# A change to a kernel

A Trainium2 kernel in raw Bass. Each change is traced through the code before it is run; then its result is given, and at the end why.

## The inputs

From the reference program:

~~~python
D_MODEL = 1024
BATCH = 1
SEQ = 1024
DEPTH = 2
CTX_LEN = 256
GRID_W = 64
N_MIXERS = 2
NA_HEADS = 16
NA_HEAD_DIM = D_MODEL // NA_HEADS
NA_WIN_ROWS = 8
NA_WIN_COLS = 16
DIFF_HEADS = 8
DIFF_HEAD_DIM = D_MODEL // (2 * DIFF_HEADS)
ROPE_THETA = 10000.0
Q_BLOCK = 128
N_EXPERTS = 16
N_GROUPS = 4
EXPERTS_PER_GROUP = N_EXPERTS // N_GROUPS
TOP_K = 2
D_EXPERT = 1024
N_MOD = 6
NORM_EPS = 1e-6
N_NA_LAYERS = (DEPTH + 1) // 2
N_DIFF_LAYERS = DEPTH // 2
kernel_name = "hybrid_natten_diffattn_grouped_moe_dit"
_drawn_inputs = setup_inputs
def setup_inputs(seed: int = 0) -> dict:
    key = jax.random.key(seed)
    ks = jax.random.split(key, 19)
    d = D_MODEL
    inv = d ** -0.5
    def normal(k, shape, std):
        return jax.random.normal(k, shape, jnp.float32) * std
    return {
        "x": normal(ks[0], (BATCH, SEQ, d), 1.0),
        "c": normal(ks[1], (BATCH, d), 1.0),
        "ctx": normal(ks[2], (BATCH, CTX_LEN, d), 1.0),
        "c_ctx": normal(ks[3], (d,), 1.0),
        "mod_w": normal(ks[4], (DEPTH, d, N_MOD * d), 0.5 * inv),
        "mod_b": normal(ks[5], (DEPTH, N_MOD * d), 0.02),
        "norm_mix": 1.0 + normal(ks[6], (DEPTH, d), 0.02),
        "norm_ffn": 1.0 + normal(ks[7], (DEPTH, d), 0.02),
        "w_qkv": normal(ks[8], (DEPTH, d, 3 * d), inv),
        "w_o": normal(ks[9], (DEPTH, d, d), inv),
        "na_rpb": normal(ks[10], (N_NA_LAYERS, NA_HEADS, 2 * NA_WIN_ROWS - 1, 2 * NA_WIN_COLS - 1), 0.1),
        "diff_lambda": normal(ks[11], (N_DIFF_LAYERS, 4, DIFF_HEAD_DIM), 0.1),
        "diff_subln": 1.0 + normal(ks[12], (N_DIFF_LAYERS, 2 * DIFF_HEAD_DIM), 0.02),
        "router_w": normal(ks[13], (d, N_EXPERTS), inv),
        "router_b": normal(ks[14], (N_EXPERTS,), 0.01),
        "expert_w_gate": normal(ks[15], (DEPTH, N_EXPERTS, d, D_EXPERT), inv),
        "expert_w_up": normal(ks[16], (DEPTH, N_EXPERTS, d, D_EXPERT), inv),
        "expert_w_down": normal(ks[17], (DEPTH, N_EXPERTS, D_EXPERT, d), D_EXPERT ** -0.5),
        "final_norm": 1.0 + normal(ks[18], (d,), 0.02),
    }
def setup_inputs(seed=0):
    import zlib
    import numpy as np
    out = dict(_drawn_inputs(seed))
    spreads = {}
    factors = {'norm_mix': 3.398, 'na_rpb': 4.908, 'diff_subln': 8.0, 'final_norm': 2.908}
    for name, (base, spread) in spreads.items():
        noise = np.random.default_rng([zlib.crc32(name.encode()), seed]).standard_normal(out[name].shape)
        drawn = base * np.exp(spread * noise) if base else spread * noise
        out[name] = jnp.asarray(drawn.astype(out[name].dtype))
    for name, factor in factors.items():
        out[name] = (out[name] * factor).astype(out[name].dtype)
    return out
~~~

## The kernel

This version passes the check below. Parts that the changes do not touch are left out, as marked.

~~~python
import math
from contextlib import ExitStack
from dataclasses import dataclass
import concourse.bass as bass
import numpy as np
from concourse import mybir
F32 = mybir.dt.float32
I32 = mybir.dt.int32
ACT = mybir.ActivationFunctionType
ALU = mybir.AluOpType
AX = mybir.AxisListType
P = 128
D = 1024
KD = D // P
SEQ, CTX = 1024, 256
LT, CT = SEQ // P, CTX // P
NT = LT + CT
NTOK = SEQ + CTX
GRID_W = 64
HALF = 512
NMOD = 6
NE, NG, EPG = 16, 4, 4
# ... lines 23 to 27 left out
WIN_ROWS, WIN_COLS = 8, 16
GRID_H = SEQ // GRID_W
BLOCK_W = P // GRID_H
NEAR = 3 * P
# ... lines 32 to 43 stand in the diff
SLOT0 = tuple([n * P for n in b] for b in BLOCKS0)
RESTS = tuple(2 * TILES[l] * P // REST[l] + NE for l in range(2))
SLOTS = tuple(SLOT0[l][FIXED] + (RESTS[l] + 1) * P for l in range(2))
NBLOCKS = tuple(n // P for n in SLOTS)
ROOM_MAX = max(max(r) for r in ROOMS)
ROOM0 = max(r[0] for r in ITEMS)
LAM_INIT = 0.8 - 0.6 * math.exp(-0.3 * (2 - 1))
C_ID, C_TRI, C_ONE, C_PERM = 0, 128, 256, 384
# ... lines 52 to 63 left out
def shape_constants():
# ... lines 65 to 73 left out
    rows = (kr[None] >= start[:, None]) & (kr[None] < start[:, None] + WIN_ROWS)
# ... lines 75 to 77 left out
    both = rows[:, None, :, None] & cols.reshape(P, 3, 1, BLOCK_W)
# ... lines 79 to 107 left out
    def __init__(self, eng, sem, base=0):
        self.eng, self.sem, self.base, self.n = eng, sem, base, 0
    def then(self, ins):
        ins.then_inc(self.sem, 1)
        self.n += 1
        self.eng.wait_ge(self.sem, self.base + self.n)
# ... lines 114 to 121 left out
def build(nc, a):
    out = a["out"]
    dram = lambda name, shape, dt=F32: nc.dram_tensor(name, shape, dt, kind="Internal").ap()
# ... lines 125 to 129 left out
    ys = dram("slot_out", [-(-max(SLOTS) // P) * P, D])
# ... lines 131 to 139 left out
    def sem(c, name):
        handle = nc.alloc_semaphore(name=unique(name))
        if name not in software:
            stage_sems.append(handle)
        return handle
    with top:
        con = sb(top, "con", [P, C_ALL])
        rows = sb(top, "rows", [P, 4, D])
# ... lines 148 to 153 left out
        ps = top.enter_context(nc.psum_tensor("ps", [P, 8 * HALF], F32))
        bank = lambda n, c0=0, c1=HALF: ps[:, n * HALF + c0:n * HALF + c1]
        ident = con[:, C_ID:C_ID + P]
# ... lines 157 to 161 left out
        QUART = 32
        UNIT = 4 * HALF
        cq = sb(top, "c_columns", [P, KD, QUART])
        def unit_rows(eng, tile, l, u, done, store):
            for q in range(4):
                flat = slice(u * UNIT + q * HALF, u * UNIT + (q + 1) * HALF)
                part = tile[q * QUART:q * QUART + 2, :]
# ... lines 169 to 250 left out
        def mix_norm(l, source, hT, wq, w_in):
            T = NT
            with ExitStack() as c:
# ... lines 254 to 269 left out
                at = lambda u, lag: 0 <= u - lag < T
# ... lines 271 to 375 left out
        def ffn_norm(l, rw, oT, wo, wo_in, wq):
# ... lines 377 to 380 left out
            with ExitStack() as c:
# ... lines 382 to 397 left out
                s_rows, s_y, s_g, s_x, s_ss, s_rstd, s_sc, s_h, s_tr, s_eva, s_evd, s_rt, s_lp, s_rw, s_ps = (sem(c, n) for n in (
# ... lines 399 to 401 left out
                s_st = [sem(c, f"h_stored{n}") for n in range(2)]
# ... lines 403 to 426 left out
                def _(pe):
                    def product(n, left, right):
                        for k in range(HK):
                            m = nc.tensor.matmul(bank(n % 3), left[:, k, :], right[:, k, :], start=k == 0, stop=k == HK - 1)
                        m.then_inc(s_y, 1)
# ... lines 432 to 463 left out
                    def transposes(t):
                        pe.wait_ge(s_h, t + 2 if t == LAST else t + 1)
                        if t >= 2:
                            pe.wait_ge(s_eva, t - 1)
                            pe.wait_ge(s_evd, t - 1)
                        for k in range(KD):
                            m = nc.tensor.transpose(bank(tbank(t) + k // 4, (k % 4) * P, (k % 4 + 1) * P), hr[:, t % 2, k * P:(k + 1) * P], ident)
                            if k % 4 == 3:
                                m.then_inc(s_tr, 1)
# ... lines 473 to 648 left out
                def _(pool):
                    def added(p, n):
                        t, side = ((2 * p, low), (2 * p, high), (2 * p + 1, high), (2 * p + 1, low))[n]
# ... lines 652 to 685 left out
        def neighbourhood(hT, oT, wo_in, wq, w_in):
            with ExitStack() as c:
# ... lines 688 to 698 left out
                T_INT, T_EDGE, T_ALL = 0, NEAR + CTX, 2 * (NEAR + CTX)
# ... lines 700 to 704 left out
                NPIECE, RING = 4 * len(UNITS), 3
                ring = oT[:, 2 * NTOK:2 * NTOK + RING * UNIT].rearrange("p (s n) -> p s n", s=RING)
# ... lines 707 to 730 left out
                N_INT, N_LAT = 6, LT
# ... lines 732 to 738 left out
                def table(i):
                    t = order[i]
                    at = T_INT if i < N_INT else T_EDGE + P if t == 0 else T_EDGE - CTX if t == LT - 1 else T_INT + NEAR
# ... lines 742 to 890 left out
                def _(pe):
# ... lines 892 to 919 left out
                    def product(g, n):
                        d = 7 * (g - STR0) + 1
                        if n == 0:
                            pe.wait_ge(s_v, g * 3)
                            pe.wait_ge(s_sw, g - STR0 + 1)
                            left, right = wq[:, 0, 0:HK, :], hT[:, 0:HK, lo]
                        elif n == 1:
                            pe.wait_ge(s_ta, 3 * (g - STR0) + 1)
                            left, right = wq[:, 0, HK:KD, :], hT[:, HK:KD, lo]
                        elif n == 2:
                            pe.wait_ge(s_td, d + 1)
                            pe.wait_ge(s_S4, 4 * (g - STR0) + 4)
                            left, right = ssum[1], tsum[1]
                        elif n == 3:
                            pe.wait_ge(s_td, d + 2)
                            left, right = ssum[0], tsum[0]
                        elif n == 4:
                            pe.wait_ge(s_td, d + 3)
                            left, right = ssum[3], hT[:, HK:KD, hi]
                        elif n == 5:
                            pe.wait_ge(s_td, d + 4)
                            left, right = ssum[2], tsum[2]
                        else:
                            pe.wait_ge(s_td, d + 6)
                            left, right = wq[:, 1, HK:KD, :], tsum[3]
                        for k in range(HK):
                            m = nc.tensor.matmul(bank(PROJ), left[:, k, :], right[:, k, :], start=k == 0, stop=k == HK - 1)
                        m.then_inc(s_pr, 1)
# ... lines 948 to 976 left out
                    def transposes(g, i, first=False):
                        n = len(near_keys(order[i]))
                        for h in range(2):
                            pe.wait_ge(s_nm, g * 2 * NS + 2 * i + h + 1)
                            for k in range(min(n, 4)):
                                m = nc.tensor.transpose(PT(h)[:, k * P:(k + 1) * P], pb[:, i % 2, h, k * P:(k + 1) * P], ident)
                            m.then_inc(s_T, 1)
                        if n > 4:
                            if not first or i:
                                pe.wait_ge(s_oT, g * NS + i)
                            for h in range(2):
                                m = nc.tensor.transpose(FIFTH[:, h, :], pb[:, i % 2, h, 4 * P:5 * P], ident)
                            m.then_inc(s_T, 1)
# ... lines 990 to 1068 left out
                def _(dve):
# ... lines 1070 to 1099 left out
                    def biased(g, i):
                        w = len(near_keys(order[i])) * P
                        if i == 0:
                            dve.wait_ge(s_tab, g * 4 + 3)
                        if i == N_INT:
                            dve.wait_ge(s_tab, g * 4 + 5)
                        for h in range(2):
                            dve.wait_ge(s_S, g * 2 * NS + 2 * i + h + 1)
                            nc.vector.tensor_tensor_reduce(out=pb[:, i % 2, h, 0:w], in0=S(h, 0, w), in1=tb[:, h, table(i)], scale=1.0, scalar=NEG,
                                                           op0=ALU.add, op1=ALU.max, accum_out=mx[:, h:h + 1]).then_inc(s_pre, 1)
                        dve.wait_ge(s_pre, g * 2 * NS + 2 * i + 2)
                        nc.vector.tensor_scalar(nmx[:, :], mx[:, :], -1.0, None, ALU.mult).then_inc(s_max, 1)
                    def normalised(g, i):
                        w = len(near_keys(order[i])) * P
                        dve.wait_ge(s_exp, g * 2 * NS + 2 * i + 2)
                        nc.vector.reciprocal(rl[:, :], ls[:, :]).then_inc(s_rl, 1)
                        dve.wait_ge(s_rl, g * NS + i + 1)
                        for h in range(2):
                            nc.vector.tensor_scalar(pb[:, i % 2, h, 0:w], pb[:, i % 2, h, 0:w], rl[:, h:h + 1], None, ALU.mult).then_inc(s_nm, 1)
# ... lines 1119 to 1137 left out
                    def group(g, par, last=False):
                        for i in range(NS):
                            output(g, i)
                            if i + 2 < NS or not last:
                                biased(g + (i + 2) // NS, (i + 2) % NS)
                                normalised(g + (i + 2) // NS, (i + 2) % NS)
# ... lines 1144 to 1146 left out
                                summed(g + 1, 1 - par, i)
                            if g * NS + i < NPIECE:
                                add_piece(g * NS + i)
# ... lines 1150 to 1159 stand in the diff
                def _(act):
                    def take(par, z, b):
                        kind, c0, w = z
# ... lines 1163 to 1219 left out
        def differential(hT, oT, wo_in, wq, w_in):
            with ExitStack() as c:
# ... lines 1222 to 1260 left out
                NM, NQK, NROT, NC = len(chunks), 5, 4, 6
# ... lines 1262 to 1386 left out
                    def transposes(g, t, r):
                        if r == 0:
                            pe.wait_ge(s_dif, g * LT + t + 1)
                        i0, i1 = rounds[r]
                        for i in range(i0, i1):
                            mm = nc.tensor.transpose(bank(TB(r), (i - i0) * P, (i - i0 + 1) * P), maps(g, t)[0][:, i * P:(i + 1) * P], ident)
                        mm.then_inc(s_T, 1)
# ... lines 1394 to 1545 left out
                def _(dve):
# ... lines 1547 to 1581 left out
                    def maxima(g, t, which=(0, 1, 2)):
                        at = (g * LT + t) * NC
# ... lines 1584 to 1662 left out
        def load_piece(sp, l, ring, p_in, e, q):
            part = lambda n: a[n].rearrange("l e d f -> (l e d) f")[bass.ds((e + l * NE) * D, D), :].rearrange("(k p) f -> p k f", p=P)
            if q < 4:
                sp.dma_start(ring[:, q, :, 0:256], part("expert_w_gate")[:, :, q * 256:(q + 1) * 256]).then_inc(p_in[q], 16)
                sp.dma_start(ring[:, q, :, 256:512], part("expert_w_up")[:, :, q * 256:(q + 1) * 256]).then_inc(p_in[q], 16)
            else:
                sp.dma_start(ring[:, q], part("expert_w_down")[:, :, (q - 4) * HALF:(q - 3) * HALF]).then_inc(p_in[q], 16)
        def experts(l, ring, p_in, token, gate, xg, s_xg):
            FB = D // P
            CM = ROOM_MAX
            F = FIRST[l]
            LASTB = BLOCKS0[l][FIXED - 1]
            NB = -(-CM // P)
            def fixed(j):
                if isinstance(j, Behind):
                    return F + j.k
                return j if isinstance(j, int) and j < F else None
# ... lines 1680 to 1685 stand in the diff
            rows_of = lambda m: [(n * P, min(m, (n + 1) * P)) for n in range(-(-m // P))]
            blocks = lambda j: rows_of(room(j))
            rounds = lambda m: KD // 2 if m <= 256 else KD
            per_round = lambda j: KD // rounds(room(j))
            by_rows = lambda j: room(j) <= P
            def before(amounts, rest):
                total = [sum(amounts[:n]) for n in range(FIXED + 1)]
                def at(j):
                    if isinstance(j, Behind):
                        return j.n * rest + (total[F + j.k] - F * rest)
                    return total[j] if isinstance(j, int) and j <= F else j * rest + (total[F] - F * rest)
# ... lines 1697 to 1704 stand in the diff
            turned = before(ahead([rounds(m) for m in ITEMS[l]], KD // 2), KD // 2)
            turned_back = lambda j: sum(0 if m <= P else KD for m in ITEMS[l][:fixed(j)])
            yrows = lambda j: sum(0 if m <= P else 2 for m in ITEMS[l][:fixed(j)])
            LAST_STEPS = 8
            with ExitStack() as c:
                idx = sb(c, "item_tokens", [P, 1], I32)
                own = sb(c, "item_gate", [P, 2, 1])
                xT = sb(c, "item_xT", [P, KD, CM])
                aT = sb(c, "item_aT", [P, FB, CM])
                sg = sb(c, "item_silu", [P, 2, CM])
                yT = sb(c, "item_yT", [P, 2, CM])
                yr = sb(c, "item_y", [P, NB, D])
                s_ix, s_own, s_part, s_xt, s_xT, s_gu, s_sg, s_a, s_y, s_yT, s_yt, s_yr, s_st, s_go = (sem(c, n) for n in (
                    "item_tokens_set", "item_gate_set", "y_part", "x_transposed", "xT_ready", "gate_up", "silu_done", "hidden_ready",
                    "down_ready", "yT_ready", "y_transposed", "y_rows", "y_stored", "waited"))
# ... lines 1720 to 1726 stand in the diff
                    flat = lambda q, r: ring[:, q, :, :].rearrange("p k f -> p (k f)")[:, r * D:(r + 1) * D]
                    pair = ((x[:, LT, :], x[:, LT + 1, :]), (yr[:, 1, :], yr[:, 2, :]), (xg[:, 1, :], xg[:, 2, :]),
                            (flat(0, 0), flat(0, 1)), (flat(0, 2), flat(0, 3)), (flat(1, 0), flat(1, 1)), (flat(1, 2), flat(1, 3)),
# ... lines 1730 to 1733 left out
                    same = aT[:, 0, P:2 * P]
                    final_row = rows[:, 1, :]
                    s_pair = [sem(c, f"y_in{n}") for n in range(LT)]
                    (s_zero, s_zs, s_nr, s_xb, s_bx, s_bxT, s_zc, s_id, s_sum, s_x, s_ss, s_rs, s_h, s_xs, s_out, s_back, s_my, s_zz,
                     s_zss, s_zo, s_fin, s_pz, s_zy) = (sem(c, n) for n in (
# ... lines 1739 to 1743 left out
                NB_ALL = NBLOCKS[l]
# ... lines 1745 to 1766 left out
                spread = 2 * T * 2 * NB_ALL
                at_blk = (yr[:, :, :].rearrange("p b d -> p (b d)")[:, 0:spread] if l == 0 else r("at_block", spread)).rearrange(
                    "p (n w b) -> p n w b", w=2, b=NB_ALL)
                blk = table[:, 0:2 * T].rearrange("p (i t) -> p i t", i=2)
                past = table[:, 2 * T:4 * T]
# ... lines 1772 to 1778 stand in the diff
                block = c.enter_context(nc.Block())
                gub = lambda j, b, w: bank((b % 2) * 2 + w, 0, room(j))
                yb = lambda j, d: bank(4 + d % 2, 0, room(j))
# ... lines 1782 to 1785 left out
                def _(dve):
                    if OLD:
                        dve.sem_inc(s_hid, 2 * OLD)
# ... lines 1789 to 1914 left out
                    def item_tables():
# ... lines 1916 to 1922 left out
                        if F < FIXED:
                            ch.then(v.tensor_copy(table[:, 64 - BEHIND:64], order[:, F:FIXED]))
                        CH_TABLE[0] = ch.n
                    def tables():
# ... lines 1927 to 1929 left out
                        ch.then(v.tensor_copy(gate[:, 0, :], GX))
                        CH_GATE[0] = ch.n
                        if l == 0:
                            ch.then(v.tensor_copy(gate[:, 1, :], GC))
# ... lines 1934 to 1939 stand in the diff
                        for r in range(KD // m):
                            dve.wait_ge(s_xt, turned(j) + r + 5)
                            nc.vector.tensor_copy(xT[:, r * m:(r + 1) * m, 0:room(j)],
                                                  xtb(r)[:, 0:m * 256 if m > 1 else room(j)].rearrange("p (k c) -> p k c", k=m)[:, :, 0:room(j)]).then_inc(s_xT, 1)
                    def gates(j, b, n, r):
                        if fixed(j) is not None:
                            return gate[0:r, n, first_block(j) + b:first_block(j) + b + 1]
                        return own[0:r, n, :]
                    def mixed_rows(j):
                        for b, (r0, r1) in enumerate(blocks(j)):
                            r = r1 - r0
                            nc.vector.tensor_scalar(yr[0:r, b, :], rows[0:r, 0, :], gates(j, b, 0, r), None, ALU.mult).then_inc(s_part, 1)
# ... lines 1952 to 1964 left out
                    def narrow_item(j):
                        if not isinstance(j, int):
                            dve.wait_ge(s_yr, j * 2)
                            nc.vector.tensor_copy(own[:, 0:1, :], gate[:, 1:2, bass.ds(first_block(j), 1)]).then_inc(s_own, 1)
                        def hidden_columns(n):
                            dve.wait_ge(s_ht, 2 * OLD + narrows(j) * 2 + n + 1)
                            nc.vector.tensor_copy(aT[:, 4 * n:4 * n + 4, 0:NARROW].rearrange("p (h i) c -> p h i c", i=2),
                                                  hidb(n).rearrange("p (i h c) -> p h i c", i=2, h=2)).then_inc(s_a, 4)
                        for n in range(2):
                            dve.wait_ge(s_sg, j * 8 + 4 * n + 4)
                            nc.vector.tensor_tensor(yT[:, n, 0:2 * P], sg[:, n, 0:2 * P], bank(2 * n, 2 * P, 4 * P), ALU.mult).then_inc(s_hid, 1)
# ... lines 1976 to 1981 left out
                        dve.wait_ge(s_st, OLD_ST + stored(j))
                        dve.wait_ge(s_y, j * 8 + 16)
                        for h in range(2):
                            part = slice(h * NARROW, (h + 1) * NARROW)
                            own_gate = gate[part, 1, first_block(j):first_block(j) + 1] if isinstance(j, int) else own[part, 0, :]
                            nc.vector.scalar_tensor_tensor(out=yr[part, 0, 0:HALF], in0=bank(4)[part], scalar=own_gate,
                                                           in1=rows[part, 0, h * HALF:(h + 1) * HALF], op0=ALU.mult, op1=ALU.mult).then_inc(s_yr, 1)
                    def last_tokens():
# ... lines 1990 to 1995 left out
                        ch.then(v.tensor_copy(at_z[:, 1:3], at_zi[:, 0:2]))
                        ch.then(v.scalar_tensor_tensor(out=at_z[:, 3:4], in0=at_z[:, 1:2], scalar=float(GRID_W - BLOCK_W), in1=at_z[:, 0:1],
                                                       op0=ALU.mult, op1=ALU.add))
# ... lines 1999 to 2004 stand in the diff
                            nc.vector.tensor_copy(xT[:, 2 * r:2 * r + 2, NARROW:NARROW + ITEMS[l][F]],
                                                  xtb(r)[:, 0:512].rearrange("p (k c) -> p k c", k=2)[:, :, 0:ITEMS[l][F]]).then_inc(s_bxT, 1)
# ... lines 2007 to 2009 left out
                    def last_item(z):
                        def product(b):
                            dve.wait_ge(s_sg, z * 8 + b + 1)
                            nc.vector.tensor_tensor(aT[:, b, 0:P], sg[:, b % 2, 0:P], bank((b % 2) * 2 + 1, 0, P), ALU.mult).then_inc(s_a, 1)
# ... lines 2014 to 2025 left out
                        def gated_rows(h):
                            dve.wait_ge(s_st, OLD_ST + stored(z))
                            dve.wait_ge(s_y, z * 8 + 4 * h + 12)
                            cols = slice(h * HALF, (h + 1) * HALF)
                            nc.vector.scalar_tensor_tensor(out=yr[:, 0, cols], in0=bank(4 + h), scalar=gate[:, 0, LASTB:LASTB + 1],
                                                           in1=rows[:, 0, cols], op0=ALU.mult, op1=ALU.mult).then_inc(s_yr, 1)
# ... lines 2032 to 2055 left out
                        for h in range(2):
                            cols = slice(h * HALF, (h + 1) * HALF)
# ... lines 2058 to 2061 left out
                        dve.wait_ge(s_rs, 2 * LT + 2)
                        nc.vector.scalar_tensor_tensor(out=zrow, in0=zrow, scalar=rstd[:, LT:LT + 1], in1=final_row,
                                                       op0=ALU.mult, op1=ALU.mult).then_inc(s_zo, 1)
# ... lines 2065 to 2070 stand in the diff
                            nc.vector.tensor_copy(own[:, 0:2 - l, :], gate[:, 0:2 - l, bass.ds(first_block(j), 1)]).then_inc(s_own, 1)
                        for b in range(FB):
                            if isinstance(j, int) and j == 0:
# ... lines 2074 to 2080 left out
                            dve.wait_ge(s_sg, j * 8 + b + 1)
                            nc.vector.tensor_tensor(aT[:, b, 0:C], sg[:, b % 2, 0:C], gub(j, b, 1), ALU.mult).then_inc(s_a, 1)
                        take_x(j + 1)
# ... lines 2084 to 2091 left out
                        if not isinstance(j, int) or j:
                            dve.wait_ge(s_st, OLD_ST + stored(j))
                        if l == 0:
                            mixed_rows(j)
                        for h in range(2):
                            if by_rows(j):
                                dve.wait_ge(s_y, j * 8 + 4 * h + 12)
# ... lines 2099 to 2173 left out
                def _(pool):
# ... lines 2175 to 2190 left out
                    if l == 1:
                        for b, (r0, r1) in enumerate(rows_of(ITEMS[l][F])):
                            at = BLOCKS0[l][F] + b
# ... lines 2194 to 2244 left out
                def _(pe):
# ... lines 2246 to 2272 left out
                    def transposes(j, behind_narrow=False):
                        pe.wait_ge(s_xg, moved(j + 1))
                        if not isinstance(j, int):
                            pe.sem_inc(s_pg, 1)
                        m = per_round(j)
                        if (not isinstance(j, int) or j) and not behind_narrow:
                            pe.wait_ge(s_a, j * 8 - 1)
                        if (not isinstance(j, int) or j > 1) and not behind_narrow:
                            pe.wait_ge(s_yr, j * 2 - 2)
                        head = isinstance(j, int) and j == 0
                        for first in range(0, KD // m, 4):
                            for b, (r0, r1) in enumerate(blocks(j)):
                                for r in range(first, first + 4):
                                    if r >= 4 and b == 0:
                                        pe.wait_ge(s_xT, turned(j) + r - 3)
                                    for k in range(r * m, (r + 1) * m):
                                        o = (k % m) * 256
                                        t = nc.tensor.transpose(xtb(r, head)[:, o + r0:o + r1], xg[0:r1 - r0, b, k * P:(k + 1) * P],
                                                                ident[0:r1 - r0, 0:r1 - r0])
                                    if b == len(blocks(j)) - 1:
                                        t.then_inc(s_xt, 1)
                    def hidden(j, n):
                        pe.wait_ge(s_hid, 2 * OLD + narrows(j) * 2 + n + 1)
                        for i in range(2):
                            m = nc.tensor.transpose(hidb(n)[:, i * P:(i + 1) * P], yT[:, n, i * P:(i + 1) * P], ident)
                        m.then_inc(s_ht, 1)
                    def narrow_item(j):
                        side = lambda h: slice(h * NARROW, (h + 1) * NARROW)
                        pe.wait_ge(s_xT, turned(j + 1))
                        for n in range(2):
                            for h in range(2):
                                pe.wait_ge(p_in[2 * n + h], j * 32 + 32)
                            for k in range(KD):
                                for h in range(2):
                                    m = nc.tensor.matmul(bank(2 * n)[side(h)], xT[:, k, 0:NARROW], ring[:, 2 * n + h, k, :],
                                                         start=k == 0, stop=k == KD - 1)
                                    if k == KD - 1:
                                        m.then_inc(s_gu, 2)
                        pe.wait_ge(s_yr, j * 2)
                        hidden(j, 0)
                        transposes(j + 1, behind_narrow=True)
                        hidden(j, 1)
                        pe.wait_ge(s_a, j * 8 + 8)
                        for h in range(2):
                            pe.wait_ge(p_in[4 + h], j * 16 + 16)
                        for f in range(FB):
                            for h in range(2):
                                m = nc.tensor.matmul(bank(4)[side(h)], aT[:, f, 0:NARROW], ring[:, 4 + h, f, :],
# ... lines 2321 to 2326 stand in the diff
                            pe.wait_ge(s_xT, turned(F) + r + 1)
                            for b, (r0, r1) in enumerate(rows_of(ITEMS[l][F])):
                                for k in (2 * r, 2 * r + 1):
                                    o = (k % 2) * 256
                                    m = nc.tensor.transpose(xtb(r)[:, o + r0:o + r1], xg[0:r1 - r0, 1 + b, k * P:(k + 1) * P],
                                                            ident[0:r1 - r0, 0:r1 - r0])
                            m.then_inc(s_bx, 1)
                    def last_along():
                        pe.wait_ge(s_zc, 3)
                        nc.tensor.matmul(bank(2, 0, P), at_z[:, 0:1].to_broadcast([P, P]), ident, start=True, stop=True).then_inc(s_id, 1)
                    def last_item(z):
                        pe.wait_ge(s_xT, turned(z + 1))
                        for b in range(FB):
                            if b % 2 == 0:
                                pe.wait_ge(p_in[b // 2], z * 32 + 32)
                            if b >= 2:
                                pe.wait_ge(s_a, z * 8 + b - 1)
# ... lines 2344 to 2347 left out
                            m.then_inc(s_gu, 1)
                        pe.wait_ge(s_yr, z * 2)
                        pe.wait_ge(s_a, z * 8 + 8)
                        for h in range(2):
                            pe.wait_ge(p_in[4 + h], z * 16 + 16)
                            for f in range(FB):
                                m = nc.tensor.matmul(bank(4 + h), aT[:, f, 0:P], ring[:, 4 + h, f, :], start=f == 0, stop=f == FB - 1)
                            m.then_inc(s_y, 4)
                        pe.wait_ge(s_zc, LAST_STEPS)
                        for h in range(2):
                            pe.wait_ge(s_yr, z * 2 + h + 1)
                            nc.tensor.matmul(bank(6 + h), same, yr[:, 0, h * HALF:(h + 1) * HALF], start=True, stop=True).then_inc(s_my, 1)
# ... lines 2360 to 2365 stand in the diff
                            if b % 2 == 0:
                                pe.wait_ge(p_in[b // 2], j * 32 + 32)
                            if b >= 2:
                                pe.wait_ge(s_a, j * 8 + b - 1)
                            if b == 1 and fixed(j) and fixed(j) != F and len(rows_of(ITEMS[l][fixed(j) - 1])) > 2:
                                pe.wait_ge(s_yr, j * 2)
                            for w in range(2):
                                for k in range(KD):
                                    m = nc.tensor.matmul(gub(j, b, w), ring[:, b // 2, k, w * 256 + (b % 2) * P:w * 256 + (b % 2 + 1) * P],
                                                         xT[:, k, x0(j):x0(j) + C], start=k == 0, stop=k == KD - 1)
                            m.then_inc(s_gu, 1)
                            if isinstance(j, int) and j == 0:
                                if b == 3:
                                    inverted()
# ... lines 2380 to 2388 stand in the diff
                        if l == 1 and isinstance(j, int) and j == F - 1:
                            behind_transposes()
                        def back(d):
                            pe.wait_ge(s_yT, turned_back(j) + d + 1)
                            if d == 0:
                                pe.wait_ge(s_xT, turned(j + 2))
                                if l == 1 and isinstance(j, int) and j == F - 1:
                                    pe.wait_ge(s_bxT, 4)
                            if d == 4:
                                pe.wait_ge(s_yr, j * 2 + 1)
# ... lines 2399 to 2403 left out
                        pe.wait_ge(s_a, j * 8 + 8)
                        if not isinstance(j, int) or j:
                            pe.wait_ge(s_yr, j * 2)
                        if final(j):
                            last_along()
                        if by_rows(j):
                            for h in range(2):
                                pe.wait_ge(p_in[4 + h], j * 16 + 16)
# ... lines 2412 to 2414 left out
                                m.then_inc(s_y, 4)
# ... lines 2416 to 2418 left out
                        for d in range(KD):
# ... lines 2420 to 2424 left out
                            m.then_inc(s_y, 1)
# ... lines 2426 to 2439 left out
                def _(act):
                    nc.scalar.activation(sc[:, :], bank(7, 0, W), ACT.Sigmoid).then_inc(s_sig, 1)
                    if OLD:
                        act.sem_inc(s_st, OLD_ST)
                    def narrow_item(j):
                        for n in range(2):
                            act.wait_ge(s_gu, j * 8 + 4 * n + 12)
                            nc.scalar.activation(sg[:, n, 0:2 * P], bank(2 * n, 0, 2 * P), ACT.Silu).then_inc(s_sg, 4)
                        act.wait_ge(s_yr, j * 2 + 2)
# ... lines 2449 to 2457 stand in the diff
                            nc.scalar.activation(sg[:, b % 2, 0:C], gub(j, b, 0), ACT.Silu).then_inc(s_sg, 1)
                        for d in range(0 if by_rows(j) else KD):
                            act.wait_ge(s_y, j * 8 + d + 9)
                            nc.scalar.activation(yT[:, d % 2, 0:C], yb(j, d), ACT.Copy).then_inc(s_yT, 1)
                        act.wait_ge(s_yr, j * 2 + 2)
                        for b, (r0, r1) in enumerate(blocks(j)):
                            act.dma_start(ys[bass.ds(slot(j) + r0, r1 - r0), :], yr[0:r1 - r0, b, :]).then_inc(s_st, 16)
                    m = per_round(0)
                    for q in range(KD // m):
                        act.wait_ge(s_xt, q + 5)
                        nc.scalar.activation(xT[:, q * m:(q + 1) * m, 0:room(0)],
                                             xtb(q, True)[:, 0:m * 256 if m > 1 else room(0)].rearrange("p (k c) -> p k c", k=m)[:, :, 0:room(0)], ACT.Copy).then_inc(s_xT, 1)
# ... lines 2470 to 2476 left out
                    if l == 1:
# ... lines 2478 to 2480 left out
                        def silu(b):
                            act.wait_ge(s_gu, end * 8 + b + 9)
                            nc.scalar.activation(sg[:, b % 2, 0:P], bank((b % 2) * 2, 0, P), ACT.Silu).then_inc(s_sg, 1)
# ... lines 2484 to 2494 left out
                    act.wait_ge(s_st, OLD_ST + stored(end))
# ... lines 2496 to 2498 left out
        s_xin = [sem(top, f"x_in{n}") for n in range(len(X_LOADS))]
# ... lines 2500 to 2506 left out
        for l in range(2):
            with ExitStack() as c:
                hT = sb(c, "hT", [P, KD, NTOK])
                wq = sb(c, "w_group", [P, 3, KD, P])
                w_in = [sem(c, f"w_group_in{n}") for n in range(3)]
                mix_norm(l, "combine" if l else None, hT, wq, w_in)
                oT = sb(c, "oT", [P, KD * NTOK])
                wo_in = sem(c, "wo_in")
                (neighbourhood if l == 0 else differential)(hT, oT, wo_in, wq, w_in)
                rw = sb(c, "router_w", [P, KD, 2 * NE])
                ffn_norm(l, rw, oT, hT, wo_in, wq)
            with ExitStack() as c:
# ... lines 2519 to 2525 stand in the diff
            if l == 0:
                nc.all_engine_barrier()
# ... lines 2528 to 2551 left out
~~~

## The check

Each version is built for the chip and then run in the instruction-level simulator with its race detector on. The run must end, and the outputs must be finite and agree with the reference within bounds. A version can fail by a data race, a semaphore race, a deadlock, NaN or inf, wrong values, a read of memory that it has not written, or a refusal by the build. The simulator fills memory that was never written with NaN and refuses most reads of bytes that still belong to an earlier tile. The race detector takes semaphore waits and drains, with what follows from them, as order. Queue order serves between TensorE's matmuls and transposes, except in the row-tile case below; on another engine it does not order a compute instruction's write after an earlier compute instruction's read, whatever the distance. It also counts as data races, when nothing orders them, two engines on one PSUM bank and 32-partition quadrant, reads included; two matmuls from different row tiles of one tiling mode into one bank and quadrant; and two Pool instructions in which different Q7 cores both read or both write the same 16 partitions, the cores being counted from each operand's start partition. A wait on an engine's compute instruction covers its earlier compute instructions. Most reads of SBUF or PSUM bytes last written under another tensor's name are refused, padding included.

## Change 1, to the kernel above

~~~diff
--- before.py
+++ after.py
@@ -32,12 +32,13 @@
 DROWS = 2 * GRID_H - 1
 TILES = (NT, LT)
 ROOMS = ((144, 320, 296, 232, 200, 160, 152, 144, 144, 144, 136, 128, 128, 128, 128),
-         (144, 272, 224, 208, 200, 168, 144, 128, 128, 128, 128, 128, 128, 64, 64))
+         (144, 272, 224, 208, 200, 168, 144, 128, 128, 96, 96, 96, 96, 64, 64))
 NARROW = 64
+MIDDLE = 96
 FIXED = NE - 1
-FIRST = (FIXED, 6)
+FIRST = (FIXED, 7)
 REST = (P, NARROW)
-RANKS = (tuple(range(FIXED)), (0, 1, 13, 2, 14, *range(3, 13)))
+RANKS = (tuple(range(FIXED)), (0, 12, 1, 13, 2, 14, 3, 4, 9, 5, 10, 6, 11, 7, 8))
 BEHIND = FIXED - FIRST[1]
 ITEMS = tuple(tuple(r[n] for n in o) for r, o in zip(ROOMS, RANKS))
 BLOCKS0 = tuple([sum(-(-m // P) for m in r[:n]) for n in range(NE)] for r in ITEMS)
@@ -1150,10 +1151,11 @@
                     dve.sem_inc(s_td, 1)
                     for n in range(NQK, LATE):
                         take_values(0, 0, n, ahead_bank[n], ahead[n])
-                    for i in range(2):
-                        biased(0, i)
-                        normalised(0, i)
+                    biased(0, 0)
+                    normalised(0, 0)
+                    biased(0, 1)
                     take_values(0, 0, LATE, ahead_bank[LATE], ahead[LATE])
+                    normalised(0, 1)
                     for g in range(GROUPS):
                         group(g, g % 2, last=g == GROUPS - 1)
                 @block.scalar
@@ -1680,6 +1682,8 @@
             room = lambda j: REST[l] if fixed(j) is None else ITEMS[l][fixed(j)]
             slot = lambda j: j * P + (SLOT0[l][FIXED] - F * P) if fixed(j) is None else SLOT0[l][fixed(j)]
             narrow = lambda j: room(j) == NARROW
+            middle = lambda j: room(j) == MIDDLE
+            STORES = {NARROW: 2, MIDDLE: 6}
             final = lambda j: isinstance(j, Behind) and j.k == BEHIND - 2
             x0 = lambda j: NARROW if isinstance(j, Behind) and j.k == 0 else 0
             first_block = lambda j: j + (BLOCKS0[l][FIXED] - F) if fixed(j) is None else BLOCKS0[l][fixed(j)]
@@ -1697,8 +1701,9 @@
                 return at
             ahead = lambda amounts, rest: [rest if n == F else m for n, m in enumerate(amounts)]
             moved = before(ahead([16 * len(rows_of(m)) for m in ITEMS[l]], 16), 16)
-            stored = before([16 * (2 if m == NARROW else len(rows_of(m))) for m in ITEMS[l]], 32 if REST[l] == NARROW else 16)
-            narrows = before([int(m == NARROW) for m in ITEMS[l]], int(REST[l] == NARROW))
+            stored = before([16 * STORES.get(m, len(rows_of(m))) for m in ITEMS[l]], 32 if REST[l] == NARROW else 16)
+            narrows = before([int(m in (NARROW, MIDDLE)) for m in ITEMS[l]], int(REST[l] == NARROW))
+            middles = lambda j: sum(m == MIDDLE for m in ITEMS[l][:fixed(j)])
             OLD = F if REST[l] == NARROW else 0
             OLD_ST = 32 * OLD
             halves = before([2 * len(rows_of(m)) for m in ITEMS[l]], 2)
@@ -1720,7 +1725,13 @@
                 if l == 0:
                     s_cols = sem(c, "next_norm_columns")
                 s_hid, s_ht, s_pg = sem(c, "hidden_rows"), sem(c, "hidden_transposed"), sem(c, "rows_waited")
+                s_gq, s_sq, s_hq = sem(c, "part_gate_up"), sem(c, "quarter_silu"), sem(c, "quarter_hidden")
                 hidb = lambda n: bank((3, 5)[n], 0, 2 * P)
+                hidq = lambda n: bank((3, 5)[n], 2 * P, 3 * P)
+                quarter = lambda q: slice(q * QUART, (q + 1) * QUART)
+                gateq = lambda n, w: bank((1, 3)[n], w * P, (w + 1) * P)
+                siluq = lambda n: aT[:, n, P:2 * P]
+                prodq = lambda n: aT[:, 2 + n, P:2 * P]
                 if l == 1:
                     at_z = rows[:, 2, HALF:HALF + 4]
                     at_zi = slots[:, LT:NT, :].rearrange("p t i -> p (t i)")
@@ -1772,7 +1783,7 @@
                 s_sig, s_ch, s_cnt, s_pos, s_tok, s_inv, s_idx, s_inv0, s_idx0, s_twice = (sem(c, n) for n in (
                     "rt_sigmoid", "rt_chain", "rt_counted", "rt_ranked", "rt_tok_in", "rt_slots_inverted", "rt_tokens_taken",
                     "rt_first_inverted", "rt_first_taken", "rt_gates_twice"))
-                TWICE = bank(7, 0, NB_ALL)
+                TWICE, FOURFOLD = bank(7, 0, NB_ALL), bank(7, NB_ALL, 2 * NB_ALL)
                 GX, TOK, GC = bank(5, 0, NB_ALL), bank(5, NB_ALL, 2 * NB_ALL), bank(4, 0, NB_ALL)
                 bc = lambda ap, shape: ap.to_broadcast(shape)
                 CH_OH, CH_BLK, CH_GATE, CH_FIRST, CH_END, CH_TABLE = [0], [0, 0], [0], [0, 0], [0], [0]
@@ -1934,6 +1945,7 @@
                         else:
                             dve.wait_ge(s_twice, 1)
                             ch.then(v.tensor_copy(gate[:, 1, :], TWICE))
+                            ch.then(v.tensor_copy(gate[:, 2, :], FOURFOLD))
                         CH_END[0] = ch.n
                     def take_x(j):
                         m = per_round(j)
@@ -1999,6 +2011,36 @@
                         ch.then(v.scalar_tensor_tensor(out=at_z[:, 3:4], in0=at_z[:, 2:3], scalar=float(BLOCK_W - GRID_W * GRID_H), in1=at_z[:, 3:4],
                                                        op0=ALU.mult, op1=ALU.add))
                         ch.then(v.tensor_copy(at_zi[:, 2:3], at_z[:, 3:4]))
+                    def middle_item(j):
+                        m = 2 * middles(j)
+                        def product(n):
+                            dve.wait_ge(s_sg, j * 8 + 4 * n + 4)
+                            nc.vector.tensor_tensor(yT[:, n, 0:2 * P], sg[:, n, 0:2 * P], bank(2 * n, 2 * P, 4 * P), ALU.mult).then_inc(s_hid, 1)
+                        def quarter_product(n):
+                            dve.wait_ge(s_sq, m + n + 1)
+                            nc.vector.tensor_tensor(prodq(n), siluq(n), gateq(n, 1), ALU.mult).then_inc(s_hq, 1)
+                        def hidden_columns(n):
+                            dve.wait_ge(s_ht, 2 * OLD + narrows(j) * 2 + n + 1)
+                            nc.vector.tensor_copy(aT[:, 4 * n:4 * n + 4, NARROW:MIDDLE], hidq(n).rearrange("p (f c) -> p f c", f=4))
+                            nc.vector.tensor_copy(aT[:, 4 * n:4 * n + 4, 0:NARROW].rearrange("p (h i) c -> p h i c", i=2),
+                                                  hidb(n).rearrange("p (i h c) -> p h i c", i=2, h=2)).then_inc(s_a, 4)
+                        product(0)
+                        quarter_product(0)
+                        quarter_product(1)
+                        hidden_columns(0)
+                        product(1)
+                        take_x(j + 1)
+                        hidden_columns(1)
+                        dve.wait_ge(s_st, OLD_ST + stored(j))
+                        dve.wait_ge(s_y, j * 8 + 16)
+                        at = slice(first_block(j), first_block(j) + 1)
+                        for q in range(4):
+                            nc.vector.scalar_tensor_tensor(out=yr[quarter(q), 1, 0:2 * P], in0=bank(5, 0, 2 * P)[quarter(q)], scalar=gate[quarter(q), 2, at],
+                                                           in1=rows[quarter(q), 0, q * 2 * P:(q + 1) * 2 * P], op0=ALU.mult, op1=ALU.mult)
+                        for h in range(2):
+                            part = slice(h * NARROW, (h + 1) * NARROW)
+                            nc.vector.scalar_tensor_tensor(out=yr[part, 0, 0:HALF], in0=bank(4)[part], scalar=gate[part, 1, at],
+                                                           in1=rows[part, 0, h * HALF:(h + 1) * HALF], op0=ALU.mult, op1=ALU.mult).then_inc(s_yr, 1)
                     def behind_columns():
                         for r in range(4):
                             dve.wait_ge(s_bx, r + 1)
@@ -2065,6 +2107,8 @@
                     def item(j):
                         if narrow(j):
                             return narrow_item(j)
+                        if middle(j):
+                            return middle_item(j)
                         C = room(j)
                         if fixed(j) is None:
                             dve.wait_ge(s_yr, j * 2)
@@ -2321,6 +2365,53 @@
                                                      start=f == 0, stop=f == FB - 1)
                                 if f == FB - 1:
                                     m.then_inc(s_y, 4)
+                    def middle_item(j):
+                        m = 2 * middles(j)
+                        side = lambda h: slice(h * NARROW, (h + 1) * NARROW)
+                        def halves_of(n):
+                            for k in range(KD):
+                                for h in range(2):
+                                    i = nc.tensor.matmul(bank(2 * n)[side(h)], xT[:, k, 0:NARROW], ring[:, 2 * n + h, k, :],
+                                                         start=k == 0, stop=k == KD - 1)
+                            return i
+                        def quarters_of(n):
+                            for k in range(KD):
+                                for q in range(4):
+                                    w = ring[:, 2 * n + q // 2, k, :].rearrange("p (w f) -> p w f", w=2)[:, :, (q % 2) * P:(q % 2 + 1) * P]
+                                    i = nc.tensor.matmul(bank((1, 3)[n], 0, 2 * P)[quarter(q)], xT[:, k, NARROW:MIDDLE], w,
+                                                         start=k == 0, stop=k == KD - 1)
+                            return i
+                        def hidden_of(n):
+                            pe.wait_ge(s_hid, 2 * OLD + narrows(j) * 2 + n + 1)
+                            pe.wait_ge(s_hq, m + 2)
+                            for i in range(2):
+                                nc.tensor.transpose(hidb(n)[:, i * P:(i + 1) * P], yT[:, n, i * P:(i + 1) * P], ident)
+                            nc.tensor.transpose(hidq(n), prodq(n), ident).then_inc(s_ht, 1)
+                        pe.wait_ge(s_xT, turned(j + 1))
+                        for n in range(2):
+                            for h in range(2):
+                                pe.wait_ge(p_in[2 * n + h], j * 32 + 32)
+                            if n == 0:
+                                halves_of(0).then_inc(s_gq, 1)
+                                quarters_of(0).then_inc(s_gu, 4)
+                            else:
+                                quarters_of(1).then_inc(s_gq, 1)
+                                halves_of(1).then_inc(s_gu, 4)
+                        pe.wait_ge(s_yr, j * 2)
+                        hidden_of(0)
+                        transposes(j + 1, behind_narrow=True)
+                        hidden_of(1)
+                        pe.wait_ge(s_a, j * 8 + 8)
+                        for h in range(2):
+                            pe.wait_ge(p_in[4 + h], j * 16 + 16)
+                        for f in range(FB):
+                            for h in range(2):
+                                nc.tensor.matmul(bank(4)[side(h)], aT[:, f, 0:NARROW], ring[:, 4 + h, f, :], start=f == 0, stop=f == FB - 1)
+                        for f in range(FB):
+                            for q in range(4):
+                                i = nc.tensor.matmul(bank(5, 0, 2 * P)[quarter(q)], aT[:, f, NARROW:MIDDLE],
+                                                     ring[:, 4 + q // 2, f, (q % 2) * 2 * P:(q % 2 + 1) * 2 * P], start=f == 0, stop=f == FB - 1)
+                        i.then_inc(s_y, 8)
                     def behind_transposes():
                         pe.wait_ge(s_xb, 16 * len(rows_of(ITEMS[l][F])))
                         for r in range(4):
@@ -2360,6 +2451,8 @@
                     def item(j):
                         if narrow(j):
                             return narrow_item(j)
+                        if middle(j):
+                            return middle_item(j)
                         C = room(j)
                         pe.wait_ge(s_xT, turned(j + 1))
                         for b in range(FB):
@@ -2380,9 +2473,10 @@
                                 elif b == 5 and l == 1:
                                     pe.wait_ge(s_ch, CH_GATE[0])
                                     for h in range(2):
-                                        m = nc.tensor.matmul(TWICE[h * NARROW:(h + 1) * NARROW, :], ident[:, 0:NARROW], gate[:, 0, :], start=True, stop=True)
-                                        if h:
-                                            m.then_inc(s_twice, 1)
+                                        nc.tensor.matmul(TWICE[h * NARROW:(h + 1) * NARROW, :], ident[:, 0:NARROW], gate[:, 0, :], start=True, stop=True)
+                                    for q in range(4):
+                                        m = nc.tensor.matmul(FOURFOLD[quarter(q), :], ident[:, NARROW:MIDDLE], gate[:, 0, :], start=True, stop=True)
+                                    m.then_inc(s_twice, 1)
                         if isinstance(j, int) and j == 0:
                             pe.wait_ge(s_ch, CH_END[0])
                         transposes(j + 1)
@@ -2449,9 +2543,32 @@
                         for h in range(2):
                             act.dma_start(ys[bass.ds(slot(j), NARROW), h * HALF:(h + 1) * HALF],
                                           yr[h * NARROW:(h + 1) * NARROW, 0, 0:HALF]).then_inc(s_st, 16)
+                    def middle_item(j):
+                        m = 2 * middles(j)
+                        def silu_half(n):
+                            nc.scalar.activation(sg[:, n, 0:2 * P], bank(2 * n, 0, 2 * P), ACT.Silu).then_inc(s_sg, 4)
+                        def silu_quarters(n):
+                            nc.scalar.activation(siluq(n), gateq(n, 0), ACT.Silu).then_inc(s_sq, 1)
+                        act.wait_ge(s_gq, m + 1)
+                        silu_half(0)
+                        act.wait_ge(s_gu, j * 8 + 12)
+                        silu_quarters(0)
+                        act.wait_ge(s_gq, m + 2)
+                        silu_quarters(1)
+                        act.wait_ge(s_gu, j * 8 + 16)
+                        silu_half(1)
+                        act.wait_ge(s_yr, j * 2 + 2)
+                        for h in range(2):
+                            act.dma_start(ys[bass.ds(slot(j), NARROW), h * HALF:(h + 1) * HALF],
+                                          yr[h * NARROW:(h + 1) * NARROW, 0, 0:HALF]).then_inc(s_st, 16)
+                        for q in range(4):
+                            act.dma_start(ys[bass.ds(slot(j) + NARROW, QUART), q * 2 * P:(q + 1) * 2 * P],
+                                          yr[quarter(q), 1, 0:2 * P]).then_inc(s_st, 16)
                     def item(j):
                         if narrow(j):
                             return narrow_item(j)
+                        if middle(j):
+                            return middle_item(j)
                         C = room(j)
                         for b in range(FB):
                             act.wait_ge(s_gu, j * 8 + b + 9)
@@ -2519,7 +2636,7 @@
                 ring = sb(c, "expert_ring", [P, 6, KD, HALF])
                 p_in = [sem(c, f"piece_in{n}") for n in range(6)]
                 token = sb(c, "slot_tokens", [P, NBLOCKS[l]], I32)
-                gate = rows[:, 2, 0:2 * NBLOCKS[l]].rearrange("p (v n) -> p v n", v=2)
+                gate = rows[:, 2, 0:(2 + l) * NBLOCKS[l]].rearrange("p (v n) -> p v n", v=2 + l)
                 xg = sb(c, "gathered", [P, -(-ROOM_MAX // P), D])
                 s_xg = sem(c, "x_gathered")
                 experts(l, ring, p_in, token, gate, xg, s_xg)
~~~

### Trace

1. The hunks in order.
- Constants: ROOMS[1] gets four rooms of 96, MIDDLE = 96, FIRST[1] = 7, and a new RANKS[1].
- `neighbourhood`, DVE prologue: `take_values(0, 0, LATE, ...)` moves ahead of `normalised(0, 1)`.
- `experts` counts: `middle`, STORES, `stored`, `narrows`, `middles`.
- New semaphores s_gq, s_sq, s_hq. New views `hidq` (banks 3, 5, columns 256:384), `gateq` (banks 1, 3), and `siluq`/`prodq` (aT columns 128:256).
- FOURFOLD in bank 7 and a third gate row, copied in the chain.
- `middle_item` on DVE, PE and ACT, with a dispatch in each `item`.
- PE at b == 5: four quarter matmuls, with s_twice on the last.
- `gate` gets 2 + l rows.

2. Item order. ITEMS[1] = 144, 96, 272, 64, 224, 64, 208 | 200, 96, 168, 96, 144, 96, 128, 128. F = 7 and BEHIND = 8. Item F-1 is 208, so it goes through the wide `item` and reaches `behind_transposes()`. Item F is 200: its `x0` is 64 and 64 + 200 = 264 fits CM = 320. `final` is k = 6, index 13, room 128. The last item, index 14, is 128, as `last_item` needs. No middle item is a register-indexed rest item, so `gate[..., at]` has a static index. Blocks: 2+1+3+1+2+1+2+2+1+2+1+2+1+1+1 = 23; RESTS = 2048/64 + 16 = 48, so NB_ALL = 23 + 49 = 72.

3. Does the third gate row collide? With it `gate` spans rows[:, 2, 0:216]; `at_z` starts at column 512. No printed line uses columns 144:216 otherwise. TWICE is bank 7 columns 0:72 and FOURFOLD 72:144. Quarter q writes partitions 32q to 32q+31 with `ident[:, NARROW:MIDDLE]`, so partition 32q+c receives gate row 64+c. `start=True` clears bits, not data, so TWICE survives. DVE copies both after s_twice 1, which the last matmul carries. PE waits CH_END before its transposes, and CH_END is recorded after the new copy.

4. Attention prologue. `take_values` for LATE now precedes `normalised(0, 1)`. Could PE issue the LATE product behind `transposes(0, 1)`, which waits s_nm for item 1? That would be a cycle. The PE order is left out, so it cannot be closed. The order `biased(0,0)`, `normalised(0,0)`, `biased(0,1)` is unchanged, so mx, nmx and s_pre counts stand.

5. Item 1, PE: m = 0. It waits s_xT, then p_in[0] and p_in[1] at 64. `halves_of(0)` fills bank 0, s_gq 1; `quarters_of(0)` fills bank 1, s_gu 16 to 20. Then bank 3, s_gq 2; bank 2, s_gu 24. ACT waits s_gq 1, s_gu 8+12 = 20, s_gq 2 and s_gu 24, reading banks 0, 1, 3, 2. Each bank is complete when read while PE writes a different one. For index 8, middles = 1 and the s_gq waits are 3 and 4; for index 12, middles = 3 and they are 7 and 8. All counts match.

6. Are banks 1 and 3 free when item 1 starts? PE passed the previous item's s_a, so its gate and up reads are finished. In wide code the extra wait at b == 1 exists only behind an item with more than two row blocks. The predecessors here are 144, 200, 168 and 144, all two blocks. The only 272 is followed by a narrow item, as before. The exact back-transpose banks are left out.

7. DVE: product(0) reads bank 0; the quarter products read banks 1 and 3 after s_sq 1 and 2. PE's `hidden_of(0)` waits s_hq m + 2 before overwriting bank 3, which covers the DVE read and, through s_sq, the ACT read. It also covers bank 1 should the following transposes reuse it. `hidden_of(1)` writes bank 5 after s_yr j*2. s_ht rises by one per n, matching `narrows`, which counts 96 and 64 alike; total[7] is 3, with 2*OLD offsetting the rest.

8. Deadlock check against the 272 item behind item 1: it has eight rounds. PE at r >= 4 waits s_xT from `take_x(2)`. DVE reaches that after hidden_columns(0), whose s_ht precedes these transposes, and product(1), which needs only halves_of(1). No cycle. `take_x` overwrites xT after s_sg, hence after s_gu 24 and every xT read.

9. Scratch inside aT: `siluq(n)` is aT[:, n, 128:256], `prodq(n)` is aT[:, 2+n, 128:256]. Item 0 used columns up to 144; PE's read of those precedes s_gu 20, which ACT awaits. Hidden columns end at 96, so nothing overlaps. Item 2 rewrites the scratch on DVE, where queue order does not protect an earlier read. DVE to s_hq to PE to s_y to DVE's `s_y, j * 8 + 16` does order it.

10. Values. Quarter q takes piece 2n + q//2, 128 features at (q%2)*128 of gate and of up, hence block 4n + q. After the transpose, column group q goes to aT[:, 4n+q, 64:96]. Down: piece 4 + q//2, 256 columns at (q%2)*256, is output column q*256, matching the rows slice and the DMA. K is 128 throughout, one row tile, and the outputs start on quadrants. Accumulations interleave only across different quadrants.

11. Legality. `scalar_tensor_tensor` has one PSUM input, and its gate and rows operands begin on the same quadrant. The moving operand w is [128, 2, 128] against an output [32, 256], 256 elements each. The Trainium skill does not say whether shapes must match beyond that; both are legal patterns. yT and sg hold 320 columns.

12. Stores: two plus four DMAs give 96, STORES says 6. DVE waits `stored(j)` before writing yr row 0 or 1, and the two s_yr increments follow the quarter writes, covering them. Ring reloads see s_gu only after both readers of a piece pair; s_y rises by 8 once. Bank 5 is rewritten after s_yr of the item. Rows 96:128 of ys are skipped, as narrow slots already skip some; the slot arithmetic is left out.

13. Weighing: no fault appears in the printed lines. The riskiest new access is PE's transpose into bank 3 over the quarter gate and up sums, closed by `pe.wait_ge(s_hq, m + 2)`. Residual doubts are the unseen PE order around LATE and the three-dimensional moving operand. The forecast is a pass.

Verdict before the run: it passes the check (chance of passing: 76 in 100).

### Result

The version passed the check. It also gave the right result on a Trainium2 chip.

## Why change 1 passed

A near version failed with a data race:

~~~text
PsumBankConflict: PSUM bank conflict (core 0): Activation READ(ps) and the earlier PE WRITE(ps) both use PSUM bank 1, partitions 0-31, and nothing orders them: the earlier instruction is PE instruction #9963 and engine Activation is only synchronized with PE instructions through #9954.
Prior Instruction I-22226 :  PE Matmult out=[dt.float32@ps_set+768:[[4096, 32], [1, 256]]] in=[dt.float32@expert_ring_2_set+9216:[[24576, 128], [256, 2], [1, 128]], dt.float32@item_xT_2_set+704:[[2560, 128], [1, 32]]] start_tensor_calc=False stop_tensor_calc=False tile_size=(128, 32) tile_position=(0, 0) 
[cut]
~~~

From that version to this one:

~~~diff
--- before.py
+++ after.py
@@ -1730,5 +1730,5 @@
                 hidq = lambda n: bank((3, 5)[n], 2 * P, 3 * P)
                 quarter = lambda q: slice(q * QUART, (q + 1) * QUART)
-                gateq = lambda n, w: bank(1, (2 * n + w) * P, (2 * n + w + 1) * P)
+                gateq = lambda n, w: bank((1, 3)[n], w * P, (w + 1) * P)
                 siluq = lambda n: aT[:, n, P:2 * P]
                 prodq = lambda n: aT[:, 2 + n, P:2 * P]
@@ -2379,10 +2379,10 @@
                                 for q in range(4):
                                     w = ring[:, 2 * n + q // 2, k, :].rearrange("p (w f) -> p w f", w=2)[:, :, (q % 2) * P:(q % 2 + 1) * P]
-                                    i = nc.tensor.matmul(bank(1, 2 * n * P, 2 * (n + 1) * P)[quarter(q)], xT[:, k, NARROW:MIDDLE], w,
+                                    i = nc.tensor.matmul(bank((1, 3)[n], 0, 2 * P)[quarter(q)], xT[:, k, NARROW:MIDDLE], w,
                                                          start=k == 0, stop=k == KD - 1)
                             return i
                         def hidden_of(n):
                             pe.wait_ge(s_hid, 2 * OLD + narrows(j) * 2 + n + 1)
-                            pe.wait_ge(s_hq, m + n + 1)
+                            pe.wait_ge(s_hq, m + 2)
                             for i in range(2):
                                 nc.tensor.transpose(hidb(n)[:, i * P:(i + 1) * P], yT[:, n, i * P:(i + 1) * P], ident)
@@ -2400,5 +2400,4 @@
                         pe.wait_ge(s_yr, j * 2)
                         hidden_of(0)
-                        pe.wait_ge(s_hq, m + 2)
                         transposes(j + 1, behind_narrow=True)
                         hidden_of(1)
~~~

The easiest place to break is the overlap of `silu_quarters(0)` on the Activation engine with PE's next quarter sums. ACT starts that read after `act.wait_ge(s_gu, j * 8 + 12)`, the increment of `quarters_of(0)`. PE waits for nothing from ACT before `quarters_of(1)`. The passing version separates the two by bank: `gateq = lambda n, w: bank((1, 3)[n], w * P, (w + 1) * P)`, with the same `(1, 3)[n]` in the matmul.

The near version kept both sets in bank 1, at different columns. Its message names a PE write at `ps_set+768`. Bank 1 begins at 512, so 768 is column 256, the n = 1 output `2 * n * P`, quarter 0. ACT was ordered only through PE #9954, while the write is #9963. The ACT instruction is cut from the message; it is likely `silu_quarters(0)`, since `silu_quarters(1)` waits `s_gq` for the end of those sums.

The deciding rule is in the message and in the Trainium skill's PSUM page: two engines on one bank and quadrant collide even at disjoint columns, and the chip raises an error. The near version was not run on a chip, as far as shown.

Moving n = 1 to bank 3 creates a second need, because `hidden_of(0)` transposes into bank 3. `pe.wait_ge(s_hq, m + 2)` meets it; no run of the old `m + n + 1` with the new banks is shown.

The trace in hindsight. The forecast was right. Step 5 decided it: it places the four sums in banks 0, 1, 3 and 2 and finds each bank complete when read, with PE writing another, which is exactly what the near version lacked. Step 7 closes the other half with `s_hq`. The last step ranks that second access as riskiest and does not single out the ACT overlap that the near run failed on.

Recounted: 23 blocks, NB_ALL 72, s_gu 20 and 24, 96 for the stores.

Step 4 rested on the left-out PE order around LATE; step 6 on left-out back-transpose banks; step 12 on unseen ring reloads and slot arithmetic. The result settles these for this version, along with step 11's three-dimensional moving operand, which built and ran correctly on the chip.

To carry over. When matmul outputs are packed more tightly so that a second engine reads one part while TensorE writes the next, compare bank and quadrant rather than columns; and when an output moves to another bank, recheck the wait in front of that bank's next writer.
